# A change to a kernel

A Trainium2 kernel in Tile. Each change is traced through the code before it is run; then its result is given, and at the end why.

## The inputs

From the reference program:

~~~python
D_MODEL = 1024
BATCH = 1
SEQ = 512
DEPTH = 2
GRID_W = 64
HEAD_DIM = 64
NA_HEADS = (D_MODEL // 2) // HEAD_DIM
GQA_Q_HEADS = (D_MODEL // 2) // HEAD_DIM
GQA_KV_HEADS = GQA_Q_HEADS // 4
NA_KH_MAX = 8
NA_KW = 16
ROPE_THETA = 10000.0
Q_BLOCK = 128
NA_WIDTH = NA_HEADS * HEAD_DIM
GQA_WIDTH = GQA_Q_HEADS * HEAD_DIM
KV_WIDTH = GQA_KV_HEADS * HEAD_DIM
MIX_WIDTH = NA_WIDTH + GQA_WIDTH
IN_SPLITS = [NA_WIDTH, NA_WIDTH, NA_WIDTH, GQA_WIDTH, KV_WIDTH, KV_WIDTH]
IN_WIDTH = sum(IN_SPLITS)
IN_SPLIT_POINTS = [int(p) for p in np.cumsum(IN_SPLITS)[:-1]]
MEM_LEN = 256
MEM_HEADS = 4
MEM_HEAD_DIM = 128
MEM_WIDTH = MEM_HEADS * MEM_HEAD_DIM
D_FF = ((8 * D_MODEL // 3 + 127) // 128) * 128
CONV_W = 3
EPS = 1e-6
NEG_INF = -1e30
kernel_name = "hybrid_na_gqa_memxattn_convffn_encoder"
_drawn_inputs = setup_inputs
def setup_inputs(seed: int = 0) -> dict:
    key = jax.random.key(seed)
    ks = jax.random.split(key, 24)
    f32 = jnp.float32
    def normal(k, shape, scale):
        return jax.random.normal(k, shape, f32) * scale
    def gain(k, shape):
        return 1.0 + 0.02 * jax.random.normal(k, shape, f32)
    L = DEPTH
    return {
        "x": normal(ks[0], (BATCH, SEQ, D_MODEL), 1.0),
        "mem": normal(ks[1], (BATCH, MEM_LEN, D_MODEL), 1.0),
        "norm_mix": gain(ks[2], (L, D_MODEL)),
        "w_in": normal(ks[3], (L, D_MODEL, IN_WIDTH), D_MODEL ** -0.5),
        "na_rpb": normal(ks[4], (L, NA_HEADS, 2 * NA_KH_MAX - 1, 2 * NA_KW - 1), 0.1),
        "gqa_q_norm": gain(ks[5], (L, HEAD_DIM)),
        "gqa_k_norm": gain(ks[6], (L, HEAD_DIM)),
        "w_out": normal(ks[7], (L, MIX_WIDTH, D_MODEL), MIX_WIDTH ** -0.5),
        "norm_mem_q": gain(ks[8], (L, D_MODEL)),
        "norm_mem_kv": gain(ks[9], (L, D_MODEL)),
        "w_mem_q": normal(ks[10], (L, D_MODEL, MEM_WIDTH), D_MODEL ** -0.5),
        "w_mem_kv": normal(ks[11], (L, D_MODEL, 2 * MEM_WIDTH), D_MODEL ** -0.5),
        "w_mem_o": normal(ks[12], (L, MEM_WIDTH, D_MODEL), MEM_WIDTH ** -0.5),
        "norm_ffn": gain(ks[13], (L, D_MODEL)),
        "w_up": normal(ks[14], (L, D_MODEL, 2 * D_FF), D_MODEL ** -0.5),
        "conv_w": normal(ks[15], (L, CONV_W, 2 * D_FF), CONV_W ** -0.5),
        "conv_b": normal(ks[16], (L, 2 * D_FF), 0.02),
        "w_down": normal(ks[17], (L, D_FF, D_MODEL), D_FF ** -0.5),
        "norm_final": gain(ks[18], (D_MODEL,)),
    }
def setup_inputs(seed=0):
    import zlib
    import numpy as np
    out = dict(_drawn_inputs(seed))
    spreads = {}
    factors = {'norm_mix': 8.0,
     'na_rpb': 3.788,
     'gqa_q_norm': 8.0,
     'gqa_k_norm': 8.0,
     'norm_mem_q': 8.0,
     'norm_mem_kv': 8.0,
     'conv_b': 2.692,
     'norm_final': 2.91}
    for name, (base, spread) in spreads.items():
        noise = np.random.default_rng([zlib.crc32(name.encode()), seed]).standard_normal(out[name].shape)
        drawn = base * np.exp(spread * noise) if base else spread * noise
        out[name] = __import__('jax').numpy.asarray(drawn.astype(out[name].dtype))
    for name, factor in factors.items():
        out[name] = (out[name] * factor).astype(out[name].dtype)
    return out
~~~

## The kernel

This version passes the check below. Parts that the changes do not touch are left out, as marked.

~~~python
from contextlib import ExitStack
import numpy as np
import concourse.bass as bass
import concourse.tile as tile
from concourse import mybir
from concourse.masks import make_identity
from concourse._compat import with_exitstack
F32 = mybir.dt.float32
F32R = mybir.dt.float32r
AF = mybir.ActivationFunctionType
ALU = mybir.AluOpType
AX = mybir.AxisListType
PSUM = bass.MemoryType.PSUM
DRAM = bass.MemoryType.DRAM
P = 128
S = 512
D = 1024
DEPTH = 2
GW = 64
ROWS = 8
NB = S // P
KC = D // P
HD = 64
MEMN = 256
MB = MEMN // P
D_FF = 2816
NF = D_FF // P
GROUPS = [(0, 8), (8, 7), (15, 7)]
EPS = 1e-6
BIG = 3.0e38
MASKED = -1.0e30
WIN = [0, 64, 192, 256]
WTYPE = [0, 1, 1, 2]
NA_ORDER = [("q", 0), ("k", 0), ("q", 1), ("k", 1), ("v", 0), ("q", 2), ("k", 2), ("q", 3), ("k", 3), ("v", 1)]
G_MIX, G_MQ, G_MKV, G_FFN, CW, CB = 0, 8, 16, 24, 32, 32 + 6 * NF
NPAR = CB + 2 * NF
GQA_ORDER = ["k", 0, 1, "v", 2, 3]
NA_FILL = 2650
GQA_FILL = [2950] * 16 + [3000, 3000, 3000, 2900]
MEM_FILL = [1, 1, 1, 2, 1, 0, 0, 2, 0, 1, 2]
MEM_STEPS = [1, 0, 1, 1, 1, 1, 1, 1, 1] + [0] * 11
N_RAW, N_W, AHEAD, AHEAD_HELD, N_WARM, N_LATE, N_FIRST = 3, 4, 2, 5, 10, 4, 3
class InOrder:
    def __init__(self, tc, engine):
        self.tc, self.engine = tc, engine
    def __getattr__(self, name):
        op = getattr(self.engine, name)
        return lambda *a, **k: self.tc.keep_in_program_order(op(*a, **k))
class Counted(InOrder):
    ns = 0.0
    def matmul(self, out, lhsT, rhs, **k):
        n = 1
        for d in rhs.shape[1:]:
            n *= d
        self.ns += max(107.0, (n + 32) / 2.4)
        return self.tc.keep_in_program_order(self.engine.matmul(out, lhsT, rhs, **k))
class Free:
    def __init__(self, engine):
        self.engine = engine
    def __getattr__(self, name):
        return getattr(self.engine, name)
class PartsView:
    def __init__(self, parts, first):
        self.parts, self.first = parts, first
    def __getitem__(self, i):
        return self.parts[self.first + i]
class Late:
    def __init__(self):
        self.todo, self.ticking = [], False
    def __call__(self, n, fn):
        self.todo.append([n if self.ticking else n + 1, fn])
    def tick(self):
        for e in self.todo:
            e[0] -= 1
        now = [e for e in self.todo if e[0] <= 0]
        self.todo = [e for e in self.todo if e[0] > 0]
        self.ticking = True
        for _, fn in now:
            fn()
        self.ticking = False
    def flush(self):
        while self.todo:
            self.tick()
class Filler:
    def __init__(self, pe, late, *gens):
        self.pe, self.late, self.gens, self.owed, self.gate = pe, late, list(gens), 0.0, None
    def closed(self):
        return not self.gens or self.gate is not None and not self.gate()
    def step(self, n):
        while n > 0 and not self.closed():
            try:
                self.gate = next(self.gens[0])
                n -= 1
            except StopIteration:
                self.gens.pop(0)
            self.late.tick()
    def run(self, ns):
        self.owed += ns
        while self.owed > 0 and not self.closed():
            t = self.pe.ns
            self.step(1)
            self.owed -= self.pe.ns - t
    def finish(self):
        self.step(1 << 30)
        assert not self.gens
        self.late.flush()
def weave(n, steps, filler, quanta):
    last = max(st[0] for st in steps if st)
    for s in range(n + last):
        pieces = iter(quanta(s))
        for st in steps:
            if st is None:
                filler(next(pieces))
            elif 0 <= s - st[0] < n:
                st[1](s - st[0])
@with_exitstack
def encoder_kernel(ctx: ExitStack, tc: tile.TileContext, t: dict, out: bass.AP):
    nc = tc.nc
    PE, SP = Counted(tc, nc.tensor), InOrder(tc, nc.sync)
    late = Late()
    ACT_IN_ORDER = InOrder(tc, nc.scalar)
    ACT, DVE, POOL = Free(nc.scalar), Free(nc.vector), Free(nc.gpsimd)
    cpool = ctx.enter_context(tc.tile_pool(name="cpool", bufs=1))
    xpool = ctx.enter_context(tc.tile_pool(name="xpool", bufs=1))
    wpool = ctx.enter_context(tc.tile_pool(name="wpool", bufs=N_W))
    rpool = ctx.enter_context(tc.tile_pool(name="rpool", bufs=22))
    tpool = ctx.enter_context(tc.tile_pool(name="tpool", bufs=10))
    spool = ctx.enter_context(tc.tile_pool(name="spool", bufs=24))
    psum = ctx.enter_context(tc.tile_pool(name="psum", bufs=2, space=PSUM))
    uid = [0]
    def nm(s):
        uid[0] += 1
        return f"{s}_{uid[0]}"
    def rtile(shape, dt=F32R):
        return rpool.tile([P, *shape], dt, tag="r", name=nm("r"), padded_shape=[P, *pad(shape)])
    def pad(shape):
        n = 1
        for s in shape[1:]:
            n *= s
        return [1024 // n, *shape[1:]]
    def rpair():
        hl = rtile((2, S))
        return hl[:, 0, :], hl[:, 1, :]
    def tmp(shape=(S,)):
        return tpool.tile([P, *shape], F32, tag="t", name=nm("t"))
    def small(n):
        return spool.tile([P, n], F32, tag="s", name=nm("s"), padded_shape=[P, 16])
    def ps(tag, bufs):
        return psum.tile([P, S], F32, tag=tag, name=nm(tag), bufs=bufs)
    ps_mm = lambda: ps("mm", 4)
    ps_s = lambda: ps("sc", 2)
    ps_t = lambda: ps("tr", 2)
    f = lambda ap: ap.bitcast(F32)
    plan, raws, ready = [], [], []
    done = [0]
    def emit_raw():
        key, loads, nk, ncol, eng = plan[len(raws)]
        if eng[1:] == "x":
            raw = rtile((nk, ncol), F32)
        else:
            raw = wpool.tile([P, nk, ncol], F32, tag="raw", name=nm("raw"), bufs=N_RAW)
        for dst, src in loads:
            SP.dma_start(dst(raw), src)
        raws.append(raw)
    def emit_split(act=ACT, cuts=2):
        n = len(ready)
        key, loads, nk, ncol, eng = plan[n]
        raw = raws[n]
        raws[n] = None
        if key[0] in ("up", "down", "memq", "memo"):
            cuts = 1
        if eng[1:] == "r":
            hi, lo = rtile((nk, ncol)), rtile((nk, ncol))
        else:
            hi = wpool.tile([P, nk, ncol], F32R, tag="hi", name=nm("hi"))
            lo = wpool.tile([P, nk, ncol], F32R, tag="lo", name=nm("lo"))
        for i in range(cuts):
            k = slice(nk * i // cuts, nk * (i + 1) // cuts)
            act.copy(hi[:, k], raw[:, k])
            (POOL if eng[0] == "P" else DVE).tensor_sub(lo[:, k], raw[:, k], f(hi)[:, k])
        ready.append((hi, lo))
    def get_w(key):
        n = done[0]
        assert plan[n][0] == key, (plan[n][0], key)
        ahead = n + 1 + AHEAD
        while ahead < min(len(plan), n + 1 + AHEAD_HELD) and plan[ahead][4][1:] == "r":
            ahead += 1
        while len(ready) < min(len(plan), ahead):
            while len(raws) < min(len(plan), len(ready) + N_RAW):
                emit_raw()
            emit_split()
        while len(raws) < min(len(plan), len(ready) + N_RAW):
            emit_raw()
        done[0] += 1
        w = ready[n]
        ready[n] = None
        return w
    def cols(key, w, k0, nk, c0, ncol, eng="P"):
        src = w[k0 * P : (k0 + nk) * P, c0 : c0 + ncol].rearrange("(k p) c -> p k c", p=P)
        if plan:
            loads = [(lambda r: r, src)]
        else:
            h = nk // 2
            loads = [(lambda r: r[:, :h], src[:, :h]), (lambda r: r[:, h:], src[:, h:])]
        plan.append((key, loads, nk, ncol, eng))
    def plan_up(l, j):
        cols(("up", j, 0), t["w_up"][l], 0, KC, P * j, P)
        cols(("up", j, 1), t["w_up"][l], 0, KC, D_FF + P * j, P)
    def plan_down(l, g):
        for m in range(KC):
            held = l + 1 == DEPTH and g + 1 == len(GROUPS) and m >= 2
            cols(("down", g, m), t["w_down"][l], *GROUPS[g], P * m, P, "Pr" if held else "P")
    def plan_memv(l, g):
        for kh in range(2):
            cols(("memv", g, kh), t["w_mem_kv"][l], 4 * kh, 4, 512 + 256 * g, 256)
    def plan_layer(l):
# ... lines 217 to 252 left out
    def mm3(ps, ah, al, bh, bl, start, stop):
        PE.matmul(ps, ah, bh, start=start, stop=False)
        PE.matmul(ps, ah, bl, start=False, stop=False)
        PE.matmul(ps, al, bh, start=False, stop=stop)
    def gemm_T(ps, w, ops, ks, first, last, c=slice(0, P)):
        wh, wl = w
        for k in ks:
            mm3(ps, wh[:, k, c], wl[:, k, c], *ops[k], k == first, k == last)
    xT = [xpool.tile([P, S], F32, tag=f"x{c}", name=f"xT{c}") for c in range(KC)]
    par = cpool.tile([P, DEPTH, NPAR], F32, name="par")
    ones = cpool.tile([P, 1], F32, name="ones")
# ... lines 264 to 270 left out
    qkg = cpool.tile([P, DEPTH, 2], F32, name="qkg")
    gfin = cpool.tile([P, KC], F32, name="gfin")
    def load_parameters():
        SP.dma_start(par[:, 0, 8:], t["par"][:, 0, 8:])
        SP.dma_start(par[:, 1], t["par"][:, 1])
        SP.dma_start(qkg, t["qkg"])
        SP.dma_start(gfin, t["gfin"])
    ident = cpool.tile([P, P], F32, name="ident")
    make_identity(nc, ident)
    pairs = cpool.tile([P, 2], F32, name="pairs")
# ... lines 281 to 283 left out
    mhalf = cpool.tile([P, 16], F32, name="mhalf")
    nc.vector.memset(mhalf, -0.5)
    def rsqrt(src, n, scale):
        v = small(n)
        DVE.tensor_scalar(v, src, scale, EPS, op0=ALU.mult, op1=ALU.add)
        r = small(n)
        POOL.tensor_tensor(r, v, mhalf[:, :n], op=ALU.pow)
        return r
    def row_rep(rstd, n, tag, bufs):
        pr = ps_t()
        for b in range(n):
            PE.matmul(pr[:, b * P : (b + 1) * P], rstd[:, b : b + 1].to_broadcast([P, P]), ident,
                      start=True, stop=True)
        rep = tpool.tile([P, n * P], F32, tag=tag, name=nm(tag), bufs=bufs)
        ACT.copy(rep, pr[:, : n * P])
        return rep
    class Norm:
        def __init__(self, gcol=None, l=None, cols=slice(0, S)):
            self.gcol, self.l, self.acc, self.last, self.cols, self.n = gcol, l, None, None, cols, cols.stop - cols.start
            if gcol is not None:
                self.hi, self.lo = [xpool.tile([P, KC, S], F32R, tag="xg", name=nm("xg"), bufs=2) for _ in range(2)]
                self.ops = [(self.hi[:, c, :], self.lo[:, c, :]) for c in range(KC)]
        def close(self, c, pm):
            DVE.tensor_add(pm, pm, xT[c])
            self.operand(c, src=pm)
            ACT.copy(xT[c], pm)
            self.square(c, src=pm)
        def operand(self, c, act=ACT, src=None):
            src = xT[c] if src is None else src
            g = par[:, self.l, self.gcol + c : self.gcol + c + 1]
            hi, lo = self.ops[c]
            act.activation(hi, src, AF.Copy, scale=g)
            DVE.scalar_tensor_tensor(lo, src, g, f(hi), op0=ALU.mult, op1=ALU.subtract)
        def square(self, c, act=ACT, eng=None, src=None):
            sq = tmp((self.n,))
            act.activation(sq, xT[c][:, self.cols] if src is None else src, AF.Square)
            eng = eng or (POOL if self.gcol is not None and c < KC - 1 else DVE)
            if self.acc is None:
                self.acc = sq
            elif c == KC - 1 and self.gcol is None:
                self.last = sq
            elif c == 1:
# ... lines 326 to 330 left out
        def stat(self):
            pv = ps_t()
            nb = self.n // P
            for b in range(nb):
                bs = slice(b * P, b * P + P)
                PE.matmul(pv[:, b : b + 1], self.acc[:, bs], ones, start=True, stop=self.last is None)
                if self.last is not None:
                    PE.matmul(pv[:, b : b + 1], self.last[:, bs], ones, start=False, stop=True)
            self.rstd = rsqrt(pv[:, 0:nb], nb, 1.0 / D)
        def spread(self):
            self.rep = row_rep(self.rstd, self.n // P, "rep", 1)
    def split_psum(hi, lo, ps, scale=None):
        if scale is None:
            ACT.copy(hi, ps)
            DVE.tensor_sub(lo, ps, f(hi))
        else:
            ACT.mul(hi, ps, scale)
            DVE.scalar_tensor_tensor(lo, ps, scale, f(hi), op0=ALU.mult, op1=ALU.subtract)
    def normalise(e, sums, col, eng=DVE):
        eng.tensor_scalar(e, e, sums[:, col : col + 1], 1.0, op0=ALU.mult, op1=ALU.mult)
    def fold(out, po, cs):
        th, o32 = tmp((2, 256)), tmp((256,))
        rows = [slice(64 * j, 64 * j + 64) for j in range(2)]
        for j, r in enumerate(rows):
            ACT.copy(th[r, j], po[64:128, j])
        for j, r in enumerate(rows):
            DVE.tensor_add(o32[r], po[0:64, j], th[r, j])
        ACT.copy(out[0][:, cs], o32)
        POOL.tensor_sub(out[1][:, cs], o32, f(out[0][:, cs]))
    def split_out(o32):
        hi, lo = rpair()
        ACT.copy(hi, o32)
        POOL.tensor_sub(lo, o32, f(hi))
        return hi, lo
    def load_mem():
        raw = [rtile((4, MEMN), F32) for _ in range(2)]
        for i in range(2):
            SP.dma_start(raw[i], t["memT"][i * 512 : (i + 1) * 512, :].rearrange("(k p) n -> p k n", p=P))
        return raw
    mops = []
    def memory_prepare(l, raw=None):
        mops.clear()
        if raw is None:
            raw = load_mem()
            yield
            yield
        for c in range(KC):
            if c % 2 == 0:
                mg = rtile((2, 2, MEMN))
            g = par[:, l, G_MKV + c : G_MKV + c + 1]
            hi, lo = mg[:, 0, c % 2, :], mg[:, 1, c % 2, :]
            src = raw[c // 4][:, c % 4, :]
            ACT.activation(hi, src, AF.Copy, scale=g)
            DVE.scalar_tensor_tensor(lo, src, g, f(hi), op0=ALU.mult, op1=ALU.subtract)
            mops.append((hi, lo))
            if c % 2 == 1:
                yield
    mem_rstd = cpool.tile([P, MB], F32, name="mem_rstd")
    mem_rep = cpool.tile([P, MEMN], F32, name="mem_rep")
    def mem_stat():
        raw = load_mem()
# ... lines 392 to 413 left out
    for _ in range(N_WARM):
# ... lines 415 to 422 left out
    for l in range(DEPTH):
# ... lines 424 to 426 left out
        def load_bias(p):
            bias[p] = [rtile((4, 256), F32) for _ in range(2)]
            for j in range(2):
                SP.dma_start(bias[p][j][:, 0:3, :], t["bias"][l, 2 * p + j])
# ... lines 431 to 440 left out
            def evict():
                mix.spread()
                for u in range(3):
                    split_qk(*NA_ORDER[u], pms[u])
            late(1, evict)
            yield
        qk, held = {}, []
        def project_qk(n, p):
            w = get_w((n, p))
            pm = ps_mm()
            gemm_T(pm, w, xg, range(0, 4), 0, KC - 1)
            yield
            gemm_T(pm, w, xg, range(4, 8), 0, KC - 1)
            if (n, p) == ("q", 0):
                mix.stat()
                held.append(pm)
            elif (n, p) == ("k", 0):
                mix.spread()
                split_qk("q", 0, held.pop())
                split_qk("k", 0, pm)
            else:
                split_qk(n, p, pm)
            yield
        def split_qk(n, p, pm):
            if n == "q":
                DVE.scalar_tensor_tensor(pm, pm, HD**-0.5, mix.rep, op0=ALU.mult, op1=ALU.mult)
                st = rtile((2, S))
                qk[n, p] = [st[:, j] for j in range(2)]
                split_q(pm, st)
                return
            DVE.tensor_mul(pm, pm, mix.rep)
            kt = [rtile((2, S)) for _ in range(2)]
            qk[n, p] = [kt[j][:, part] for part in range(2) for j in range(2)]
            split_k(pm, kt, (l, p) == (0, 0))
        def split_k(pm, kt, near):
# ... lines 476 to 484 left out
            def double():
                for k, (r, o) in zip(kt, rows):
                    SP.dma_start(f(k[o]), f(k[r]))
            if not near:
                late(2, double)
        def split_q(pm, st):
            halves = [(st[:, j], slice(64 * j, 64 * j + 64), slice(64 - 64 * j, 128 - 64 * j)) for j in range(2)]
            for v, r, o in halves:
                ACT.copy(v[r], pm[r])
            for v, r, o in halves:
                DVE.tensor_sub(v[o], pm[r], f(v[r]))
        vblk = [None, None]
        def project_v(g):
            w = [get_w(("v", g, kh)) for kh in range(2)]
            vs = [rtile((2, 4, P)) for _ in range(4)]
            vblk[g] = {P * b: vs[b // 2][:, b % 2] for b in range(NB)}
            vblk[g].update({P * b + 64: vs[2 + b // 2][:, b % 2] for b in range(NB - 1)})
            for b in range(NB):
                pm = ps_mm()[:, :256]
                bs = slice(b * P, b * P + P)
                for k in range(KC):
                    wh, wl = (v[:, k % 4, :] for v in w[k // 4])
                    mm3(pm, xg[k][0][:, bs], xg[k][1][:, bs], wh, wl, k == 0, k == KC - 1)
                v = vblk[g][P * b]
                split_psum(v[:, :, 0:HD], v[:, :, HD:P], pm.rearrange("p (h d) -> p h d", d=HD), mix.rstd[:, b : b + 1])
                if b > 0:
                    o = vblk[g][P * b - 64]
                    ACT.copy(o[0:64], vblk[g][P * b - P][64:128])
                    ACT.copy(o[64:128], v[0:64])
                yield
        na = {}
        parts = [None] * 8
        def na_scores(u):
            p, bp = divmod(u, 2)
            if bp == 0 and p + 1 < 4:
                load_bias(p + 1)
            qst, kst = qk["q", p], qk["k", p]
            sc = [ps_s().rearrange("p (i n) -> p i n", i=2) for _ in range(2)]
            for i in range(2):
                b = 2 * bp + i
                qs, ks = slice(b * P, b * P + P), slice(WIN[b], WIN[b] + 256)
                for j in range(2):
                    for part in range(2):
                        PE.matmul(sc[j][:, i, :], qst[j][:, qs], kst[2 * part + j][:, ks], start=part == 0, stop=part == 1)
            nmx, sums = small(4), small(4)
            es = [tmp((2, 256)) for _ in range(2)]
            for j in range(2):
                for i in range(2):
                    b = 2 * bp + i
                    col = slice(2 * j + i, 2 * j + i + 1)
                    DVE.tensor_tensor_reduce(
                        out=sc[j][:, i, :], in0=sc[j][:, i, :], in1=bias[p][j][:, WTYPE[b], :],
                        op0=ALU.add, op1=ALU.min, scale=-1.0, scalar=BIG, accum_out=nmx[:, col])
            for j in range(2):
                for i in range(2):
                    col = slice(2 * j + i, 2 * j + i + 1)
                    ACT.activation(es[j][:, i, :], sc[j][:, i, :], AF.Exp, bias=nmx[:, col], scale=-1.0,
                                   accum_out=sums[:, col])
            na[u] = es, sums
        def na_normalise(u):
            es, sums = na[u]
            DVE.reciprocal(sums, sums)
            for j in range(2):
                for i in range(2):
                    if i or j:
                        normalise(es[j][:, i, :], sums, 2 * j + i, POOL)
                    else:
                        ACT.activation(es[j][:, i, :], es[j][:, i, :], AF.Copy, scale=sums[:, 2 * j + i : 2 * j + i + 1])
            na[u] = es
        def na_transpose(u):
            es = na[u]
            pts = []
            for j in range(2):
                tr = ps_t()
                for i in range(2):
                    for c in range(2):
                        PE.transpose(tr[:, (2 * i + c) * P : (2 * i + c + 1) * P], es[j][:, i, c * P : (c + 1) * P], ident)
                pt = rtile((2, S))
                split_psum(pt[:, 0, :], pt[:, 1, :], tr)
                pts.append(pt)
            na[u] = pts
        o32s = {}
        def na_values(u):
            p, bp = divmod(u, 2)
            pts = na.pop(u)
            if bp == 0:
                o32s[p] = tmp()
            th, tt = tmp((2, 2, P)), tmp((2, 2, P))
            for j in range(2):
                po = ps_mm().rearrange("p (i n q) -> p i n q", i=2, n=2)
                for i in range(2):
                    b = 2 * bp + i
                    for c in range(2):
                        PE.matmul(po[:, i], vblk[p // 2][WIN[b] + P * c][:, 2 * (p % 2) + j, :],
                                  pts[j][:, :, (2 * i + c) * P : (2 * i + c + 1) * P], start=c == 0, stop=c == 1)
                r = slice(64 * j, 64 * j + 64)
                ACT.copy(th[r], po[64:128])
                DVE.tensor_add(tt[r], po[0:64], th[r])
            DVE.tensor_add(o32s[p][:, 256 * bp : 256 * bp + 256].rearrange("p (i q) -> p i q", i=2), tt[:, :, 0], tt[:, :, 1])
            if bp == 1:
                parts[p] = split_out(o32s.pop(p))
                bias[p] = None
                del qk["q", p], qk["k", p]
                if p % 2 == 1:
                    vblk[p // 2] = None
        gq, gk, gvt, gtab, r2 = [None] * 4, [], [], [], []
        def gqa_tables():
            for i in range(2):
                POOL.tensor_mul(gtab[0][:, i], gtab[0][:, i], mix.rep)
            r2.append(small(NB))
            POOL.tensor_mul(r2[0], mix.rstd, mix.rstd)
        def gqa_project(g):
            w = get_w(("g", g))
            pm = ps_mm()
            for h in range(2):
                gemm_T(pm, w, xg, range(4 * h, 4 * h + 4), 0, KC - 1)
                if h == 0:
                    yield
            if g == "v":
                gqa_v(pm)
            else:
                gqa_rope(g, pm)
            yield
        def gqa_v(pm):
            u = tmp()
            DVE.tensor_mul(u, pm, mix.rep)
            def turn():
                tr = ps_t()
                for b in range(NB):
                    PE.transpose(tr[:, b * P : (b + 1) * P], u[:, b * P : (b + 1) * P], ident)
                gvt.append(rtile((NB, 2, P)))
                split_psum(gvt[0][:, :, :, 0:HD], gvt[0][:, :, :, HD:P], tr.rearrange("p (b h d) -> p b h d", b=NB, h=2))
            late(2, turn)
        def gqa_rope(g, pm):
            gain = qkg[:, l, 0:1] if g != "k" else qkg[:, l, 1:2]
            xs, xr, sq, cc = tmp(), tmp(), tmp(), tmp()
            ACT.activation(xs, pm, AF.Copy, scale=gain)
            ACT.activation(sq, pm, AF.Square)
            DVE.scalar_tensor_tensor(cc, pm, gain, gtab[0][:, 0], op0=ALU.mult, op1=ALU.mult)
            def rotate():
                for i in range(4):
                    SP.dma_start(xr[32 * i : 32 * i + 32], xs[32 * (i ^ 1) : 32 * (i ^ 1) + 32])
                POOL.tensor_mul(xr, xr, gtab[0][:, 1])
                POOL.tensor_add(xr, cc, xr)
                pv = ps_t()
                for b in range(NB):
                    PE.matmul(pv[:, 2 * b : 2 * b + 2], sq[:, b * P : (b + 1) * P], pairs, start=True, stop=True)
                v, r = small(2 * NB), small(2 * NB)
                DVE.tensor_tensor(v.rearrange("p (b j) -> p b j", j=2), pv[:, 0 : 2 * NB].rearrange("p (b j) -> p b j", j=2),
                                  r2[0].unsqueeze(2).to_broadcast([P, NB, 2]), op=ALU.mult)
                DVE.tensor_scalar(v, v, *((1.0 / HD, EPS) if g == "k" else (1.0, EPS * HD)), op0=ALU.mult, op1=ALU.add)
                POOL.tensor_tensor(r, v, mhalf[:, : 2 * NB], op=ALU.pow)
                POOL.tensor_copy(sq.rearrange("p (b d) -> p b d", d=HD), r.unsqueeze(2).to_broadcast([P, 2 * NB, HD]))
                late(3, norm)
            def norm():
                pr = ps_mm()
                for b in range(NB):
                    PE.matmul(pr[:, b * P : (b + 1) * P], sq[:, b * P : (b + 1) * P], ident, start=True, stop=True)
                DVE.tensor_mul(pr, xr, pr)
                if g == "k":
                    gk.extend(rtile((2, S)) for _ in range(2))
                    split_k(pr, gk, False)
                else:
                    gq[g] = rtile((2, S))
                    split_q(pr, gq[g])
            late(2, rotate)
        ga, gpt = {}, {}
        def gqa_scores(u):
            i, b = divmod(u, NB)
            qs = slice(b * P, b * P + P)
            assert gq[i] is not None and gk and gvt
            sc = [ps_s() for _ in range(2)]
            for j in range(2):
                for part in range(2):
                    PE.matmul(sc[j], gq[i][:, j, qs], gk[j][:, part], start=part == 0, stop=part == 1)
            nmx, sums = small(2), small(2)
            es = []
            for j in range(2):
                c = slice(j, j + 1)
                DVE.tensor_reduce(nmx[:, c], sc[j], axis=AX.X, op=ALU.max, negate=True)
                e = tmp()
                ACT.activation(e, sc[j], AF.Exp, bias=nmx[:, c], accum_out=sums[:, c])
                es.append(e)
            ga[u] = es, sums
        def gqa_normalise(u):
            es, sums = ga[u]
            DVE.reciprocal(sums, sums)
            for j in range(2):
                normalise(es[j], sums, j, POOL)
            ga[u] = es
        def gqa_transpose_p(u):
            es = ga.pop(u)
            ib = u % 2
            if ib == 0:
                w = xpool.tile([P, KC, S], F32R, tag="xg", name=nm("xg"), bufs=2)
                w = w.rearrange("p (j n a) q -> p j n (a q)", j=2, n=2)
                gpt[u // 2] = [[w[:, j, n].rearrange("p (b i q) -> p b i q", i=2, q=P) for n in range(2)] for j in range(2)]
            for j in range(2):
                tr = ps_t()
                for k in range(NB):
                    PE.transpose(tr[:, k * P : (k + 1) * P], es[j][:, k * P : (k + 1) * P], ident)
                hi, lo = (v[:, :, ib, :] for v in gpt[u // 2][j])
                split_psum(hi, lo, tr.rearrange("p (k n) -> p k n", n=P))
        gpo, whole = {}, [False] * 4
        def gqa_values(u, j):
            if u % 2 == 0:
                return
            i, bp = divmod(u // 2, 2)
            if j == 0:
                gpo[u] = ps_mm().rearrange("p (j n) -> p j n", j=2)
            po, pts = gpo[u], gpt[u // 2]
            for k in range(NB):
                for n in range(2):
                    PE.matmul(po[:, j], gvt[0][:, k, j, :], pts[j][n][:, k].rearrange("p i n -> p (i n)"),
                              start=k == 0 and n == 0, stop=k == NB - 1 and n == 1)
            if j == 0:
                return
            del gpo[u], gpt[u // 2]
            if bp == 0:
                parts[4 + i] = rpair()
            fold(parts[4 + i], po, slice(256 * bp, 256 * bp + 256))
            whole[i] = bp == 1
        def out_na():
            for m in range(KC):
                if m % 2 == 0:
                    w = get_w(("outn", m // 2))
                pm = ps_mm()
                c = slice(P * (m % 2), P * (m % 2) + P)
                gemm_T(pm, w, parts[0:4], range(0, 2), 0, 3, c)
                yield
                gemm_T(pm, w, parts[0:4], range(2, 4), 0, 3, c)
                DVE.tensor_add(xT[m], xT[m], pm)
                yield
        def close_rows(name, n, ops, ready, norm, *between):
            w, rows = [], []
            yield lambda: ready(1)
            for m in range(n):
                if m % 2 == 0:
                    w.append(get_w((name, 0, m // 2)))
                rows.append((ps_mm(), w[m // 2], slice(P * (m % 2), P * (m % 2) + P)))
                gemm_T(*rows[m][:2], ops, range(2), 0, 3, rows[m][2])
                yield
            yield lambda: ready(2)
            for pm, ws, c in rows:
                gemm_T(pm, ws, ops, [2], 0, 3, c)
            for gen in between:
                yield from gen
            yield lambda: ready(3)
            norm = norm()
            for m in range(KC):
                if m < n:
                    pm, ws, c = rows[m]
                    gemm_T(pm, ws, ops, [3], 0, 3, c)
                else:
                    if m // 2 == len(w):
                        w.append(get_w((name, 0, m // 2)))
                    pm = ps_mm()
                    gemm_T(pm, w[m // 2], ops, range(4), 0, 3, slice(P * (m % 2), P * (m % 2) + P))
                norm.close(m, pm)
        memk, memv = [], []
        def memory_keys():
            yield lambda: len(mops) == KC
            for h in range(4):
                if h % 2 == 0:
                    kt = rtile((2, 2, MEMN))
                    memk.extend((kt[:, i, 0, :], kt[:, i, 1, :]) for i in range(2))
                pm = ps_mm()[:, :MEMN]
                gemm_T(pm, get_w(("memk", h)), mops, range(KC), 0, KC - 1)
                u = tmp((MEMN,))
                DVE.tensor_mul(u, pm, mem_rep)
                ACT.copy(memk[h][0], u)
                DVE.tensor_sub(memk[h][1], u, f(memk[h][0]))
                yield
        def memory_values(g):
            if g == 0:
                memv.extend(rpair() for _ in range(MB))
            w = [get_w(("memv", g, kh)) for kh in range(2)]
            for b in range(MB):
                pm = ps_mm()[:, :256]
                bs = slice(b * P, b * P + P)
                for k in range(KC):
                    wh, wl = (v[:, k % 4, :] for v in w[k // 4])
                    mm3(pm, mops[k][0][:, bs], mops[k][1][:, bs], wh, wl, k == 0, k == KC - 1)
                c = slice(256 * g, 256 * g + 256)
                split_psum(memv[b][0][:, c], memv[b][1][:, c], pm, mem_rstd[:, b : b + 1])
                yield
        if l > 0:
            load_bias(0)
        units = [project_v(p) if n == "v" else project_qk(n, p) for n, p in NA_ORDER]
        nns = []
        attn_fill = Filler(
            PE, late, *([project_first(), *units[3:]] if l == 0 else units), *[gqa_project(g) for g in GQA_ORDER],
            out_na(), memory_keys(), memory_values(0),
            close_rows("outg", 2, PartsView(parts, 4), lambda k: whole[k], lambda: nns.append(Norm(G_MQ, l)) or nns[0],
                       memory_values(1)))
        attn_fill.step(N_FIRST if l == 0 else N_FIRST + 5)
        def na_quanta(s):
            if s == 3:
                gtab.append(rtile((2, S), F32))
                SP.dma_start(gtab[0], t["rope"])
                gqa_tables()
            return [NA_FILL] * 3
        weave(8, [(2, na_transpose), None, (1, na_normalise), (0, na_scores), None, (2, na_values), None], attn_fill.run, na_quanta)
        ms = Filler(PE, late, mem_stat() if l == 0 else memory_prepare(l))
        def gqa_quanta(s):
            ms.step(MEM_STEPS[s])
            return [GQA_FILL[s]]
        weave(4 * NB, [(2, gqa_transpose_p), (1, gqa_normalise), (0, gqa_scores), (3, lambda u: gqa_values(u, 0)),
                       (4, lambda u: gqa_values(u, 1)), None], attn_fill.run, gqa_quanta)
        attn_fill.finish()
        nn = nns[0]
        mq = nn
        mqs, ma, mpt, mo, unscaled = [None] * 4, {}, {}, [None] * 4, []
        def mem_query(h, pm):
            DVE.scalar_tensor_tensor(pm, pm, 128.0**-0.5, mq.rep, op0=ALU.mult, op1=ALU.mult)
            mqs[h] = rpair()
            split_psum(*mqs[h], pm)
        def mem_project(*heads):
            ws, pms = {}, {}
            for ks in (range(0, KC - 2, 2), range(KC - 2, KC, 2)):
                for h in heads:
                    if h not in ws:
                        ws[h], pms[h] = get_w(("memq", h)), ps_mm()
                    for k in ks:
                        gemm_T(pms[h], ws[h], mq.ops, range(k, k + 2), 0, KC - 1)
                        if k + 2 == KC and unscaled is not None:
                            unscaled.append((h, pms[h]))
                        elif k + 2 == KC:
                            mem_query(h, pms[h])
                        yield
        def mem_scores(u):
            h, bp = divmod(u, 2)
            sc = ps_s().rearrange("p (i n) -> p i n", i=2)
            for i in range(2):
                qs = slice((2 * bp + i) * P, (2 * bp + i + 1) * P)
                mm3(sc[:, i, :], *(v[:, qs] for v in mqs[h]), *memk[h], True, True)
            nmx, sums = small(2), small(2)
            DVE.tensor_reduce(nmx, sc, axis=AX.X, op=ALU.max, negate=True)
            e = tmp((2, 256))
            for i in range(2):
                ACT.activation(e[:, i, :], sc[:, i, :], AF.Exp, bias=nmx[:, i : i + 1], accum_out=sums[:, i : i + 1])
            ma[u] = e, sums
        def mem_normalise(u):
            e, sums = ma[u]
            DVE.reciprocal(sums, sums)
            for i in range(2):
                normalise(e[:, i, :], sums, i)
            ma[u] = e
        def mem_transpose(u):
            h, bp = divmod(u, 2)
            e = ma.pop(u)
            if bp == 0:
                mpt[h] = [rtile((2, NB, P)) for _ in range(2)]
            tr = ps_t()
            for i in range(2):
                for c in range(2):
                    PE.transpose(tr[:, (2 * c + i) * P : (2 * c + i + 1) * P], e[:, i, c * P : (c + 1) * P], ident)
            hi, lo = (v[:, :, 2 * bp : 2 * bp + 2, :] for v in mpt[h])
            split_psum(hi, lo, tr.rearrange("p (c i n) -> p c i n", c=2, i=2))
        def mem_values(u):
            h, bp = divmod(u, 2)
            if bp == 0:
                return
            ph, pl = mpt.pop(h)
            po = ps_mm()
            for c in range(2):
                vh, vl = (v[:, h * P : (h + 1) * P] for v in memv[c])
                mm3(po, vh, vl, ph[:, c].rearrange("p b n -> p (b n)"), pl[:, c].rearrange("p b n -> p (b n)"), c == 0, c == 1)
            mo[h] = rpair()
            split_psum(*mo[h], po)
        nn = Norm(G_FFN, l)
        fill = Filler(PE, late, mem_project(0, 1), mem_project(2), mem_project(3), close_rows("memo", 3, mo, lambda k: mo[k] is not None, lambda: nn))
        fill.step(7)
        mq.stat()
        fill.step(2)
        mq.spread()
        for h, pm in unscaled:
            mem_query(h, pm)
        unscaled = None
        fill.step(1)
        weave(8, [(2, mem_transpose), (1, mem_normalise), (0, mem_scores), (3, mem_values), None], fill.step,
              lambda s: [MEM_FILL[s]])
        fill.finish()
        ffn = nn
        acts = {}
        def up_project(j, side):
            pm = ps_mm()
            gemm_T(pm, get_w(("up", j, side)), ffn.ops, range(KC), 0, KC - 1)
            return pm
        def up_first():
            ws, us = [], []
            for side in range(2):
                ws.append(get_w(("up", 0, side)))
                us.append(ps_mm())
                gemm_T(us[side], ws[side], ffn.ops, range(KC - 1), 0, KC - 1)
# ... lines 880 to 888 left out
        def up(j):
            up_finish(j, [up_project(j, side) for side in range(2)])
        def up_finish(j, us):
            for side in range(2):
                u = tmp()
                DVE.tensor_mul(u, us[side], ffn.rep)
                us[side] = u
            cs = []
            for side in range(2):
                ch = side * NF + j
# ... lines 899 to 937 left out
        def down_last(g):
# ... lines 939 to 941 left out
            def scale(half, m):
                xc = xT[m][:, 256 * half : 256 * half + 256]
                POOL.tensor_scalar(xc, xc, gfin[:, m : m + 1], 1.0, op0=ALU.mult, op1=ALU.mult)
            def finish(norm):
                norm.spread()
                y = [rtile((4, 256), F32) for _ in range(2)]
                for k in range(KC):
                    yk, xk = y[k // 4][:, k % 4], xT[k][:, norm.cols]
                    if k in scaled:
                        POOL.tensor_mul(yk, xk, norm.rep)
                    else:
                        DVE.scalar_tensor_tensor(yk, xk, gfin[:, k : k + 1], norm.rep, op0=ALU.mult, op1=ALU.mult)
                for k in range(0, KC, 2):
                    SP.dma_start(out[k * P : (k + 2) * P, norm.cols].rearrange("(k p) n -> p k n", p=P),
                                 y[k // 4][:, k % 4 : k % 4 + 2])
# ... lines 957 to 995 left out
def _head_order():
    return np.arange(HD).reshape(2, 2, HD // 4).transpose(1, 0, 2).reshape(HD)
def _rope_tables():
    tok = np.arange(S)
    col, row = tok // ROWS, tok % ROWS
    pos = np.stack([row, col], axis=-1).astype(np.float32)
    nf = HD // 4
    inv = np.float32(10000.0) ** (-np.arange(nf, dtype=np.float32) / np.float32(nf))
    ang = (pos[:, :, None] * inv.astype(np.float32)).astype(np.float32)
    c, s = np.cos(ang).reshape(S, 2 * nf).T, np.sin(ang).reshape(S, 2 * nf).T
    tab = np.stack([np.concatenate([c, c, c, c]), np.concatenate([-s, s, -s, s])], axis=1)
    return np.ascontiguousarray(tab.astype(np.float32))
def _in_order():
    order = _head_order()
    heads = [1536 + HD * h for p in range(4) for h in (p, p + 4)] + [2048, 2048 + HD]
    return np.concatenate([np.arange(1536), *[h + order for h in heads], np.arange(2176, 2304)])
def _bias_index():
    q = np.arange(P)
    k = np.arange(256)
    ro = (k % ROWS)[None, :] - (q % ROWS)[:, None] + ROWS - 1
    ci = np.empty((P, 3, 256), np.int64)
    for y, (q0, k0) in enumerate(((0, 0), (16, 8), (48, 32))):
        qc, kc = q0 + q // ROWS, k0 + k // ROWS
        s0 = np.clip(qc - 8, 0, GW - 16)[:, None]
        dc = kc[None, :] - qc[:, None]
        ci[:, y] = np.where((kc >= s0) & (kc < s0 + 16), dc + 15, 31)
    return np.broadcast_to(ro[:, None, :], ci.shape), ci
def kernel(**inputs):
# ... lines 1024 to 1026 left out
    L = DEPTH
    def chunks(v):
        return v.reshape(L, -1, P).transpose(2, 0, 1)
    order = _head_order()
    arrays = {
# ... lines 1032 to 1038 left out
        "qkg": np.stack([np.tile(a[n][:, order], 2).T for n in ("gqa_q_norm", "gqa_k_norm")], axis=2),
# ... lines 1040 to 1048 left out
    t = {n[3:]: nc.dram_tensor(n, v.shape, mybir.dt.from_np(v.dtype), kind="ExternalInput").ap() for n, v in arrays.items()}
    out = nc.dram_tensor("out_0", (D, S), F32, kind="ExternalOutput").ap()
# ... lines 1051 to 1056 left out
~~~

## The check

Each version is built for the chip and then run in the instruction-level simulator with its race detector on. The run must end, and the outputs must be finite and agree with the reference within bounds. A version can fail by a data race, a semaphore race, a deadlock, NaN or inf, wrong values, a read of memory that it has not written, or a refusal by the build. The simulator fills memory that was never written with NaN and refuses most reads of bytes that still belong to an earlier tile. Tile gives a tile its slot at its first write; tiles of one tag take their slots in the order in which the code first writes them, while other ready work may be reordered; a deadlock over slots is found when the kernel is built.

## Change 1, to the kernel above

~~~diff
--- before.py
+++ after.py
@@ -36,7 +36,7 @@
 NPAR = CB + 2 * NF
 GQA_ORDER = ["k", 0, 1, "v", 2, 3]
 NA_FILL = 2650
-GQA_FILL = [2950] * 16 + [3000, 3000, 3000, 2900]
+GQA_FILL = [2300] * 16 + [3000] * 4
 MEM_FILL = [1, 1, 1, 2, 1, 0, 0, 2, 0, 1, 2]
 MEM_STEPS = [1, 0, 1, 1, 1, 1, 1, 1, 1] + [0] * 11
 N_RAW, N_W, AHEAD, AHEAD_HELD, N_WARM, N_LATE, N_FIRST = 3, 4, 2, 5, 10, 4, 3
@@ -54,11 +54,14 @@
             n *= d
         self.ns += max(107.0, (n + 32) / 2.4)
         return self.tc.keep_in_program_order(self.engine.matmul(out, lhsT, rhs, **k))
-class Free:
-    def __init__(self, engine):
-        self.engine = engine
+class Switched:
+    def __init__(self, tc, engine, ordered):
+        self.tc, self.engine, self.ordered = tc, engine, ordered
     def __getattr__(self, name):
-        return getattr(self.engine, name)
+        op = getattr(self.engine, name)
+        if self.ordered[0]:
+            return lambda *a, **k: self.tc.keep_in_program_order(op(*a, **k))
+        return op
 class PartsView:
     def __init__(self, parts, first):
         self.parts, self.first = parts, first
@@ -119,7 +122,8 @@
     PE, SP = Counted(tc, nc.tensor), InOrder(tc, nc.sync)
     late = Late()
     ACT_IN_ORDER = InOrder(tc, nc.scalar)
-    ACT, DVE, POOL = Free(nc.scalar), Free(nc.vector), Free(nc.gpsimd)
+    ordered = [False]
+    ACT, DVE, POOL = [Switched(tc, e, ordered) for e in (nc.scalar, nc.vector, nc.gpsimd)]
     cpool = ctx.enter_context(tc.tile_pool(name="cpool", bufs=1))
     xpool = ctx.enter_context(tc.tile_pool(name="xpool", bufs=1))
     wpool = ctx.enter_context(tc.tile_pool(name="wpool", bufs=N_W))
@@ -621,21 +625,24 @@
             ACT.activation(xs, pm, AF.Copy, scale=gain)
             ACT.activation(sq, pm, AF.Square)
             DVE.scalar_tensor_tensor(cc, pm, gain, gtab[0][:, 0], op0=ALU.mult, op1=ALU.mult)
-            def rotate():
+            def swap():
                 for i in range(4):
                     SP.dma_start(xr[32 * i : 32 * i + 32], xs[32 * (i ^ 1) : 32 * (i ^ 1) + 32])
-                POOL.tensor_mul(xr, xr, gtab[0][:, 1])
-                POOL.tensor_add(xr, cc, xr)
                 pv = ps_t()
                 for b in range(NB):
                     PE.matmul(pv[:, 2 * b : 2 * b + 2], sq[:, b * P : (b + 1) * P], pairs, start=True, stop=True)
-                v, r = small(2 * NB), small(2 * NB)
+                v = small(2 * NB)
                 DVE.tensor_tensor(v.rearrange("p (b j) -> p b j", j=2), pv[:, 0 : 2 * NB].rearrange("p (b j) -> p b j", j=2),
                                   r2[0].unsqueeze(2).to_broadcast([P, NB, 2]), op=ALU.mult)
                 DVE.tensor_scalar(v, v, *((1.0 / HD, EPS) if g == "k" else (1.0, EPS * HD)), op0=ALU.mult, op1=ALU.add)
+                late(1, lambda: rotate(v))
+            def rotate(v):
+                r = small(2 * NB)
                 POOL.tensor_tensor(r, v, mhalf[:, : 2 * NB], op=ALU.pow)
                 POOL.tensor_copy(sq.rearrange("p (b d) -> p b d", d=HD), r.unsqueeze(2).to_broadcast([P, 2 * NB, HD]))
-                late(3, norm)
+                POOL.tensor_mul(xr, xr, gtab[0][:, 1])
+                POOL.tensor_add(xr, cc, xr)
+                late(2, norm)
             def norm():
                 pr = ps_mm()
                 for b in range(NB):
@@ -647,7 +654,7 @@
                 else:
                     gq[g] = rtile((2, S))
                     split_q(pr, gq[g])
-            late(2, rotate)
+            late(1, swap)
         ga, gpt = {}, {}
         def gqa_scores(u):
             i, b = divmod(u, NB)
@@ -724,12 +731,15 @@
                 rows.append((ps_mm(), w[m // 2], slice(P * (m % 2), P * (m % 2) + P)))
                 gemm_T(*rows[m][:2], ops, range(2), 0, 3, rows[m][2])
                 yield
+            for _ in range(len(between) and 1):
+                next(between[0])
+                yield
             yield lambda: ready(2)
             for pm, ws, c in rows:
                 gemm_T(pm, ws, ops, [2], 0, 3, c)
+            yield lambda: ready(3)
             for gen in between:
                 yield from gen
-            yield lambda: ready(3)
             norm = norm()
             for m in range(KC):
                 if m < n:
@@ -770,6 +780,7 @@
                 yield
         if l > 0:
             load_bias(0)
+        ordered[0] = l > 0
         units = [project_v(p) if n == "v" else project_qk(n, p) for n, p in NA_ORDER]
         nns = []
         attn_fill = Filler(
@@ -778,6 +789,7 @@
             close_rows("outg", 2, PartsView(parts, 4), lambda k: whole[k], lambda: nns.append(Norm(G_MQ, l)) or nns[0],
                        memory_values(1)))
         attn_fill.step(N_FIRST if l == 0 else N_FIRST + 5)
+        ordered[0] = True
         def na_quanta(s):
             if s == 3:
                 gtab.append(rtile((2, S), F32))
@@ -865,6 +877,7 @@
         weave(8, [(2, mem_transpose), (1, mem_normalise), (0, mem_scores), (3, mem_values), None], fill.step,
               lambda s: [MEM_FILL[s]])
         fill.finish()
+        ordered[0] = False
         ffn = nn
         acts = {}
         def up_project(j, side):
~~~

### Trace

1. The diff, in order:
   - `GQA_FILL` becomes 2300 for trips 0-15 and 3000 for trips 16-19.
   - `Free` becomes `Switched`. While `ordered[0]` holds, every ACT, DVE and POOL instruction is kept in program order.
   - `rotate` splits into `swap` and `rotate(v)`. It touches `xr`, `sq`, `v` and `r` (tags "t", "s") and one "tr" bank.
   - `close_rows` takes one piece of `between[0]` before `ready(2)` and the rest after `ready(3)`. It touches "mm" banks and the wpool "hi"/"lo" slots.
   - `ordered[0]` is set to `l > 0`, then True before the NA weave, and False after the memory phase.

2. Is the flag read at the right time? `__getattr__` runs at each call such as `ACT.copy(...)`, so the mode is that of emission time. `emit_split(act=ACT)` binds the Switched object, not a method, so weight splits emitted by `get_w` are ordered too. Operands and engines stay as they were.

3. The rope split.
   - `sq` is written by the Square, read by the `pairs` matmuls in `swap`, and then overwritten in `rotate`. That is a WAR dependency which Tile tracks.
   - `v` is passed as an argument. `r` is written by the pow before the `tensor_copy` reads it.
   - `xr` is filled by four DMAs covering partitions 0-127 before `POOL.tensor_mul`. `norm` reads `xr` and `sq` two ticks later.
   - The ticks are 1+1+2, against 2+3 before. No unwritten read arises.

4. The generator split. For "memo", `between` is empty, so `range(0)` runs nothing. For "outg", `next(between[0])` takes both memv weights and emits b=0; `yield from gen` later resumes at b=1. The key order stays outg0, memv(1,0), memv(1,1), outg1, so the assertion in `get_w` holds. `memv` was filled for g == 0 earlier, and `mops` is complete through the gate of `memory_keys`.

5. Weight slots. "hi" and "lo" have `N_W` = 4 slots each, and `get_w` splits through n + AHEAD, two past the current one.
   - At memv(1,0) the split weights are outg0, memv(1,0), memv(1,1) and outg1: four.
   - At memv(1,1), outg2 is added: a fifth.
   - outg0 is needed until the `[3]` products after `ready(3)`. Both memv weights are needed until b=1, now also after `ready(3)`.
   - So the ACT copy into outg2's `hi` must wait for b=1 or for the `[3]` products.
   - This count assumes that these plan entries have no "r" suffix. `plan_layer` is left out, so that stays an assumption.
   - For comparison, memo holds 2 + 2 ahead, `project_v` 2 + 2, and `mem_project(0, 1)` 2 + 2. All fit four.

6. Does that fetch occur before the last fold is emitted? For layer 1, using the `Counted` costs:
   - Costs: 512 columns cost 226.7 ns, 256 cost 120, and 128 or fewer cost 107.
   - The first 8 steps consume q0, k0, q1 and k1.
   - Work left: four qk units 21.8 us; two v units 23.0; six gqa units 32.6 plus about 4.3 for late matmuls; out_na 21.8; memory keys 11.5; memv(0) 5.8; two outg rows 2.7. The total is about 123.5 us.
   - Supply: NA gives 10 trips x 3 x 2650 = 79.5 us. GQA trips 0-15 add 36.8, making 116.3. Then s=16 reaches 119.3, s=17 reaches 122.3, s=18 reaches 125.3 and s=19 reaches 128.3.
   - The `ready(1)` gate opened at s=11 (u=7, offset 4). The gate on `mops` opens well before that work is due.
   - Therefore `next(between[0])` runs in the filler of s=18. Fewer late matmuls inside `run` would only make it earlier.

7. The program order at that point.
   - s=18: `gqa_values(15, 0)` takes `gpo[15] = ps_mm()`. The filler then emits ACT copy hi(outg2), then the b=0 memv matmuls, then the ACT split of b=0.
   - s=19: `gqa_values(15, 1)` runs its matmuls, followed by `fold` with `ACT.copy(th[r, j], po[64:128, j])`.
   - The b=1 matmuls come after that.

8. Can b=1 still run, since it does not read the fold's result? "mm" has 4 banks. Held are outg row 0, outg row 1, `gpo[15]` and memv b=0, so b=1 needs a fifth. Who frees one?
   - Rows 0 and 1 are freed after the `[3]` products and `norm.close`. Those need `parts[7]`, which the fold writes.
   - `gpo[15]` is freed by the fold, whose ACT copies stand behind hi(outg2).
   - b=0 is freed by its split, whose ACT op also stands behind hi(outg2).
   
   All four wait for ACT, and ACT waits for a wpool slot that only b=1 or the `[3]` products free. The circle closes.

9. Did the old version avoid this? Its ACT was `Free`, so the split of b=0 and the fold could pass the waiting copy hi(outg2). It also emitted b=1 before `ready(3)`. Both escapes are removed together. The Trainium skill's PSUM page gives strict FIFO for that engine's queue, so nothing at run time would let the fold overtake either.

10. Remaining places.
    - memo: `get_w` at m=2 gives memo0 to memo3, four slots. memq weights are released by earlier PE work whose banks earlier ACT or DVE work frees. This closes.
    - `ordered[0] = False` before the FFN restores the old freedom there.
    - Layer 0's start (`project_first`) is left out. It sees `ordered` False until the first steps are done, as before.
    - PSUM sharing between engines still goes through Tile's dependencies, so no race appears.

11. Weighing. The one serious finding is a slot cycle: the fifth wpool tile blocks in-order ACT while four "mm" banks wait on ACT. It would be met when the kernel is built. It rests on outg and memv weights living in wpool, which the omitted `plan_layer` could contradict with an "r" entry, and on the filler count, which has about 1.8 us of margin. The forecast is a deadlock.

Verdict before the run: it deadlocks (chance of passing: 36 in 100).

### Result

The version deadlocked.

~~~text
DeadlockException: Deadlock detected!
Tile hi_537_2841 (needed by I-2843, InstTensorCopy from kernel.py::63) is waiting for a slot of tag 'hi' of pool 'wpool' (bufs=4); all of that tag's slots are held by hi_511_2671, hi_514_2680, hi_528_2801, hi_534_2833.
Tile raw_539_2847 (needed by I-2848, InstDMACopy from kernel.py::48) is waiting for a slot of tag 'raw' of pool 'wpool' (bufs=3); all of that tag's slots are held by raw_516_2686, raw_530_2807, raw_536_2839.
Tile mm_543_2898 (needed by I-2899, InstMatmult from kernel.py::56) is waiting for a slot of tag 'mm' of pool 'psum' (bufs=4); all of that tag's slots are held by mm_531_2810, mm_532_2817, mm_533_2824, mm_540_2849.
If the tiles on a line above must be live at the same time, raise bufs= for their tag or give some of them another tag.
  line 1064, in kernel: with tile.TileContext(nc, schedule_with_timeline_sim=True) as tc:
~~~

## Trying a fix

Steps 5 to 8 found it: `hi_537` is outg2 behind outg0, both memv weights and outg1 (511, 514, 528, 534); `mm_543` is b=1 behind two rows, `gpo[15]` and b=0 (531, 532, 533, 540). Holding outg2 back until b=1 is emitted breaks the circle without another slot.

~~~diff
--- before.py
+++ after.py
@@ -184,8 +184,8 @@
             (POOL if eng[0] == "P" else DVE).tensor_sub(lo[:, k], raw[:, k], f(hi)[:, k])
         ready.append((hi, lo))
-    def get_w(key):
+    def get_w(key, more=AHEAD):
         n = done[0]
         assert plan[n][0] == key, (plan[n][0], key)
-        ahead = n + 1 + AHEAD
+        ahead = n + 1 + more
         while ahead < min(len(plan), n + 1 + AHEAD_HELD) and plan[ahead][4][1:] == "r":
             ahead += 1
@@ -769,5 +769,5 @@
             if g == 0:
                 memv.extend(rpair() for _ in range(MB))
-            w = [get_w(("memv", g, kh)) for kh in range(2)]
+            w = [get_w(("memv", g, kh), AHEAD - g * kh) for kh in range(2)]
             for b in range(MB):
                 pm = ps_mm()[:, :256]
~~~

Only the fetch of memv(1,1) looks one weight less ahead, so four wpool pairs suffice. The b=0 split and the fold have no waiting copy before them, and outg2 is split at `get_w` of outg1, after b=1 is emitted. Key order and values are unchanged. The risk is a second cycle in the newly ordered engines, over the "r" or "t" slots or in layer 1, which the first deadlock may have hidden; the counts printed show none. Chance of passing: 77 in 100.

The patched version passed the check.

The run confirms that with outg2 held back until b=1 is emitted, neither this cycle nor a second one remains in the check; the version was not run on a chip. The patch cures the fault for the check and keeps the whole change. It gives up one weight of look-ahead at memv(1,1), so outg2's split and the raw load behind it come later. It does not show how many slots stay free elsewhere.

## Why change 1 failed

The rule is that an instruction kept in program order must not wait for a slot whose release depends, here through a PSUM bank, on a later instruction of the same engine. It comes from the message and the kept order. Before the change `Free` let the fold and the b=0 split pass the waiting copy. Step 9's other escape is weaker: with ACT kept in order, b=1 emitted before `ready(3)` still lacks a bank while `gpo[15]` is held.

On a chip. The build stops while the instructions are being ordered, so no program exists and nothing reaches a chip.

The trace in hindsight. Steps 5 to 8 decided it, and they hold. The recount of step 6 agrees: 123.5 us of work against 122.3 at s=17 and 125.3 at s=18. The tile numbers fit the order of step 7: the bank of `gpo[15]`, then the splits of outg1 and outg2, the bank of b=0, two fold tiles, and the bank of b=1.

The message settles step 5's doubt over the left-out `plan_layer`: the tiles concerned are in `wpool`. Step 6 counted layer 1; tile numbers this low make layer 0 the likelier place of the stop. The patched version passed, so the first deadlock hid no second fault that the check finds.

To carry over. When an engine is switched to program order or part of a generator is moved, count the live slots of each prefetch tag at that point, and check whether the release of a slot that is waited for depends, directly or through another slot such as a PSUM bank, on a later instruction of the same in-order engine.
